# A change to a kernel

A Trainium2 kernel in raw Bass. Each change is traced through the code before it is run; then its result is given, and at the end why.

## The inputs

From the reference program:

~~~python
D_MODEL = 1024
BATCH = 1
SEQ = 512
DEPTH = 1
FOX_HEADS = 4
FOX_HEAD_DIM = D_MODEL // 16
RET_HEADS = 4
RET_HEAD_DIM = D_MODEL // 16
GDN_HEADS = 4
GDN_HEAD_DIM = D_MODEL // 8
FOX_WIDTH = FOX_HEADS * FOX_HEAD_DIM
RET_WIDTH = RET_HEADS * RET_HEAD_DIM
GDN_WIDTH = GDN_HEADS * GDN_HEAD_DIM
D_MIX = FOX_WIDTH + RET_WIDTH + GDN_WIDTH
Q_BLOCK = 128
RET_CHUNK = 128
GDN_CHUNK = 64
CONV_WIDTH = 4
RET_ANGLE_BASE = 10000.0
N_GROUPS = 4
EXPERTS_PER_GROUP = 8
TOP_K_EXPERTS = 2
EXPERT_FF = D_MODEL // 4
NORM_EPS = 1e-6
IN_SPLITS = (FOX_WIDTH, FOX_WIDTH, FOX_WIDTH, FOX_HEADS,
             RET_WIDTH, RET_WIDTH, RET_WIDTH, RET_WIDTH,
             GDN_WIDTH, GDN_WIDTH, GDN_WIDTH, GDN_WIDTH, GDN_HEADS, GDN_HEADS)
D_IN = sum(IN_SPLITS)
kernel_name = "hybrid_fox_retnet_gdn_hmoe"
F32 = jnp.float32
~~~

The reference program's inputs, by name, type and shape:

~~~text
x: float32 [1, 512, 1024]
norm1_w: float32 [1, 1024]
w_in: float32 [1, 1024, 3852]
fox_forget_bias: float32 [1, 4]
gdn_conv_w: float32 [1, 4, 1536]
gdn_a_log: float32 [1, 4]
gdn_dt_bias: float32 [1, 4]
gdn_norm_w: float32 [1, 128]
w_out: float32 [1, 1024, 1024]
norm2_w: float32 [1, 1024]
router_group_w: float32 [1, 1024, 4]
router_group_b: float32 [1, 4]
router_expert_w: float32 [1, 1024, 32]
router_expert_b: float32 [1, 4, 8]
expert_w1: float32 [1, 4, 8, 1024, 256]
expert_w3: float32 [1, 4, 8, 1024, 256]
expert_w2: float32 [1, 4, 8, 256, 1024]
final_norm_w: float32 [1024]
~~~

## The kernel

This version passes the check below. Parts that the changes do not touch are left out, as marked.

~~~python
from contextlib import ExitStack
import math
import numpy as np
import concourse.bass as bass
from concourse import mybir
F32 = mybir.dt.float32
F32R = mybir.dt.float32r
I32 = mybir.dt.int32
U32 = mybir.dt.uint32
ACT = mybir.ActivationFunctionType
ALU = mybir.AluOpType
AX_X = mybir.AxisListType.X
P = 128
D = 1024
S = 512
T = S // P
KC = D // P
HK = KC // 2
NH = 4
HD = 64
GW = NH * P
EPS = 1e-6
NG = 4
EG = 8
NE = NG * EG
FF = 256
CAP = 64
PAIRS = NE // 2
NEG = -1e30
LEVELS = 6
FQ, FK, FV, FFG = 0, 256, 512, 768
RQ, RK, RV, RG = 772, 1028, 1284, 1540
GQ, GK, GV, GZ, GA, GB = 1796, 2308, 2820, 3332, 3844, 3848
WMAX = 260
GROUPS = [("n", "zb", GZ + 260, 260), ("n", "fv", FV, 260),
          ("t", "v0", GV, 256), ("t", "v1", GV + 256, 256), ("t", "k0", GK, 256), ("t", "k1", GK + 256, 256),
          ("t", "q0", GQ, 256), ("t", "q1", GQ + 256, 256),
          ("n", "rq", RQ, 256), ("n", "rk", RK, 256), ("n", "rv", RV, 256), ("n", "za", GZ, 260), ("n", "rg", RG, 256),
          ("t", "fq", FQ, 256), ("t", "fk", FK, 256)]
GIDX = {g[1]: i for i, g in enumerate(GROUPS)}
NIN = len(GROUPS)
NOUT = 4
GR_IN = 2 * NIN
GR = GR_IN + 2 * NOUT
AFTER = {g: [] for g in range(GR_IN)}
for _i in range(NIN):
    AFTER[2 * _i + 1].append(("evac", _i))
AFTER[3].append(("gates",))
AFTER[5].append(("gcum",))
AFTER[6] += [("vt", 0), ("vt", 1)]
AFTER[7].append(("cB",))
AFTER[8] += [("vt", 2), ("vt", 3)]
AFTER[9].append(("sq", 0, 0))
AFTER[11].append(("sq", 0, 1))
AFTER[12].append(("ss", 0))
AFTER[13].append(("sq", 1, 0))
AFTER[15].append(("sq", 1, 1))
AFTER[16] += [("ss", 1), ("kt",)]
AFTER[17] += [("prep", 0), ("prep", 1)]
AFTER[18].append(("xt", 0))
for _i in range(LEVELS):
    AFTER[18 + _i].append(("lv", 0, _i))
AFTER[24] += [("fin", 0), ("prep", 2), ("prep", 3)]
AFTER[25].append(("xt", 1))
for _i in range(LEVELS - 1):
    AFTER[25 + _i].append(("lv", 1, _i))
AFTER[26].append(("silu",))
AFTER[29] += [("lv", 1, LEVELS - 1), ("fin", 1)]
FOX = [(u // T, u % T) for u in range(NH * T)]
KSTEPS = len(FOX) + 2
WS = {3 * n: n for n in range(1, T)}
OO = {3 * n + 1: n for n in range(T)}
RS = {3 * n + 2: n for n in range(NH)}
RO = {3 * n + 3: n for n in range(NH)}
MT = [0, 1, 4, 5, 6, 7, 2, 3]
PW = [S - j * P for j in range(T)]
POFF = [sum(PW[:j]) for j in range(T)]
def tensor_orders():
    a, b = [("par",)] + [("xT", t, i) for t in range(T) for i in range(2)], []
    for g in range(GR_IN):
        if g % 2 == 0:
            kind = GROUPS[g // 2][0]
            a += [("y", g // 2, n) for n in range(T if kind == "n" else 2)]
        for task in AFTER[g]:
            if task[0] == "vt":
                b.append(task)
            elif task[0] == "gcum":
                b.append(task)
            elif task[0] == "cB":
                b += [("cB", h) for h in range(NH)]
            elif task[0] == "ss":
                b.append(task)
            elif task[0] == "kt":
                b += [("kt", h) for h in range(NH)]
            elif task[0] == "prep":
                b += [(n, task[1]) for n in ("gcB", "bB", "KK", "QK")]
            elif task[0] == "xt":
                b += [("XT", 2 * task[1]), ("XT", 2 * task[1] + 1)]
            elif task[0] == "lv":
                _, pr, lv = task
                b += [("Y", 2 * pr, lv), ("Y", 2 * pr + 1, lv)]
                if lv:
                    b += [("UT", 2 * pr, lv), ("UT", 2 * pr + 1, lv)]
                b += [("Xp" if lv < LEVELS - 1 else "Up", 2 * pr + i, lv) for i in range(2)]
            elif task[0] == "fin":
                for t in (2 * task[1], 2 * task[1] + 1):
                    b += [("wT", t), ("u0", t)]
    b += [("rT", i) for i in range(4)]
    for k in range(KSTEPS):
        if k < 16:
            a.append(("fS", k))
        if 1 <= k <= 16:
            a.append(("fT", k - 1))
        if k >= 2:
            a.append(("fO", k - 2))
        if k in WS:
            b.append(("wS", WS[k]))
        if k in OO:
            b.append(("o", OO[k]))
            if OO[k] < T - 1:
                b.append(("Sp", OO[k]))
        if k in RS:
            b += [("rS", RS[k], j) for j in range(T)]
        if k in RO:
            b.append(("rO", RO[k]))
    a += [("mT", c) for c in MT]
    for n in range(NOUT):
        a += [("y", NIN + n, t) for t in range(T)]
    b += [("hT", 0), ("hT", 1), ("lgT",)] + [("hT", c) for c in range(2, KC)] + [("lg",), ("rank",)]
    return a, b
ORDER_A, ORDER_B = tensor_orders()
BANK = {}
for _base, _order in ((0, ORDER_A), (4, ORDER_B)):
    _uses, _at, _held = [0] * 4, 0, None
    for _name in _order:
        if _at % 4 == _held:
            _at += 1
        _b = _at % 4
        BANK[_name] = (_base + _b, _uses[_b])
        _uses[_b] += 1
        if _name == ("lgT",):
            _held = _b
        _at += 1
CONST = {}
_at = 0
for _name, _n in [("ident", P), ("eps", 1), ("eps128", 1), ("ones", P), ("iota", CAP), ("tok1", T), ("thr", 8),
                  ("desc", NE), ("gdesc", NG), ("rankm", P), ("tri", P), ("strict", P), ("negmask", P), ("nM1", P),
                  ("cos", T * 32), ("sin", T * 32), ("nM", LEVELS * P), ("dm", NH * S)]:
    CONST[_name] = (_at, _n)
    _at += _n
NCONST = _at
NSTAY = CONST["tri"][0]
def constant_table():
    c = np.zeros((P, NCONST), np.float32)
    def put(name, v):
        a, n = CONST[name]
        c[:, a:a + n] = np.asarray(v, np.float32).reshape(P, n)
    r = np.arange(P)
    row, col = r[:, None], r[None, :]
    put("tri", row <= col)
    put("rankm", row < col)
    put("ident", row == col)
    put("strict", row < col)
    put("ones", np.ones((P, P)))
    put("negmask", np.where(col > row, NEG, 0.0))
    put("nM1", -((row % 2 == 0) & (col == row + 1)).astype(np.float32))
    lv = []
    for n in range(LEVELS):
        b = 2 << n
        lv.append(-((row // (2 * b) == col // (2 * b)) & (row % (2 * b) >= b) & (col % (2 * b) < b)).astype(np.float32))
    put("nM", np.stack(lv, 1))
    dm = []
    for h in range(NH):
        rel = np.arange(S)[None, :] - row
        dm.append(np.where(rel >= 0, np.exp(np.maximum(rel, 0) * math.log1p(-(2.0 ** (-5 - h)))), 0.0) * HD ** -0.5)
    put("dm", np.stack(dm, 1))
    lin = (np.arange(HD // 2, dtype=np.float32) / np.float32(HD // 2 - 1)).astype(np.float32)
    inv = (np.float32(1.0) / np.power(np.float32(10000.0), lin).astype(np.float32)).astype(np.float32)
    pos = (np.arange(T)[None, :] * P + row).astype(np.float32)
    ang = (pos[:, :, None] * inv[None, None, :]).astype(np.float32).astype(np.float64)
    put("cos", np.cos(ang))
    put("sin", np.sin(ang))
    put("iota", np.tile(np.arange(CAP), (P, 1)))
    put("tok1", pos + 1)
    put("thr", np.tile(np.arange(8) * CAP, (P, 1)))
    put("desc", np.tile(NE - np.arange(NE), (P, 1)))
    put("gdesc", np.tile(NG - np.arange(NG), (P, 1)))
    put("eps", np.full((P, 1), EPS))
    put("eps128", np.full((P, 1), EPS * P))
    return c
def build(nc, consts, x, n1w, w_in, foxb, convw, alog, dtb, gnw, w_out, n2w, rgw, rgb, rew, reb,
          ew1, ew3, ew2, fnw, out):
    KB = 1024
    BASE = 16512
    C0 = 0
    R1 = 17 * KB
    R2 = R1 + 32 * KB
    RM = R2 + 29 * KB
    R7 = RM + 16 * KB
    R8 = R7 + 12 * KB
    R9 = R8 + 12 * KB
    R5 = R9 + 20 * KB
    R4 = R5 + 8 * KB
    R3 = R4 + 20 * KB
    with ExitStack() as ctx:
        def at(name, shape, offset, dt=F32):
            return nc.alloc_sbuf_tensor_at(name, shape, dt, offset=BASE + offset)
        def sem(name):
            return ctx.enter_context(nc.semaphore(name))
        arena = ctx.enter_context(nc.sbuf_tensor("arena", [P, (229344 - BASE) // 4 - 16], F32))
        CT = at("CT", [P, NCONST], C0)
        def const(name, *dims):
            a, n = CONST[name]
            v = CT[:, a:a + n]
            return v if not dims else v.rearrange(dims[0], **dims[1])
        tri, ident, strict, negmask = const("tri"), const("ident"), const("strict"), const("negmask")
        ones, eps = const("ones"), const("eps")
        nM = const("nM", "p (l n) -> p l n", dict(l=LEVELS))
        dm = const("dm", "p (h n) -> p h n", dict(h=NH))
        cosT = const("cos", "p (t n) -> p t n", dict(t=T))
        sinT = const("sin", "p (t n) -> p t n", dict(t=T))
        q0 = 17 * KB - 992
        assert NCONST * 4 <= q0 - 64
        PDT = at("PDT", [P, 4], q0 + 32)
        PAL = at("PAL", [P, 4], q0 + 64)
        PFB = at("PFB", [P, 4], q0 + 96)
        PRB = at("PRB", [P, NG + NE], q0 + 128)
        PCW = at("PCW", [P, 4, 12], q0 + 288)
        PGN = at("PGN", [P, P], q0 + 480)
        assert q0 + 480 + 512 <= R1
        hHi = at("hHi", [P, KC, S], R1, F32R)
        hLo = at("hLo", [P, KC, S], R1 + 16 * KB, F32R)
        gsz = HK * WMAX * 4
        raw = [at(f"raw{i}", [P, HK, WMAX], R2 + i * gsz) for i in range(3)]
        whi = [at(f"whi{i}", [P, HK, WMAX], R2 + (3 + i) * gsz, F32R) for i in range(2)]
        wlo = [at(f"wlo{i}", [P, HK, WMAX], R2 + (5 + i) * gsz, F32R) for i in range(2)]
        assert 7 * gsz <= 29 * KB
        X0 = at("X0", [P, T, D], RM)
        mix = at("mix", [P, T, D], RM)
        rq = at("rq", [P, T, 256], R7)
        rk = at("rk", [P, T, 256], R7 + 4 * KB)
        rv = at("rv", [P, T, 256], R7 + 8 * KB)
        oret = at("oret", [P, T, 256], R7)
        osq = at("osq", [P, T, 256], R7 + 4 * KB)
        fqT = at("fqT", [P, 2, S], R8)
        fkT = at("fkT", [P, 2, S], R8 + 4 * KB)
        fv = at("fv", [P, T, 256], R8 + 8 * KB)
        cB8 = at("cB8", [P, NH, S], R9)
        n1b = at("n1b", [P, D], R9 + 12 * KB)
        PW48 = at("PW48", [4 * 12, P], R9)
        rqs = at("rqs", [P, 16], q0 - 64)
        junk = at("junk", [P, D], R9 + 8 * KB)
        cacc = [at(f"cacc{i}", [P, S], R9 + (8 + 2 * i) * KB) for i in range(2)]
        vS = [at(f"vS{i}", [P, S], R9 + (12 + 2 * i) * KB) for i in range(2)]
        nrm = [at(f"nrm{i}", [P, S], R4 + 2 * i * KB) for i in range(4)]
        rtmp = [at(f"rtmp{i}", [P, T, NH, 32], R9 + (8 + 2 * i) * KB) for i in range(4)]
        Sx = [at(f"Sx{i}", [P, S], R9 + (8 + 2 * i) * KB) for i in range(2)]
        Pf = [at(f"Pf{i}", [P, S], R9 + (12 + 2 * i) * KB) for i in range(2)]
        PT = [at(f"PT{i}", [P, T, P], R9 + (16 + 2 * i) * KB) for i in range(2)]
        small = at("small", [P, 1024], R9 + 16 * KB)
        attnT = at("attnT", [P, T, NH, P], R5)
        def pair(name, slot):
            return [at(f"{name}{i}", [P, NH, P], R4 + (slot * 2 + i) * 2 * KB) for i in range(2)]
        Nm, Xm, Um, Ym, Dm = (pair(n, i) for i, n in enumerate(("Nm", "Xm", "Um", "Ym", "Dm")))
        rqT = at("rqT", [P, 2, S], R4)
        rkT = at("rkT", [P, 2, S], R4 + 4 * KB)
        retP = at("retP", [P, sum(PW)], R4 + 8 * KB)
        St = at("St", [P, NH, P], R4 + 18 * KB)
        qT = at("qT", [P, NH, S], R3)
        kT = at("kT", [P, NH, S], R3 + 8 * KB)
        vb = at("vb", [P, T, NH, P], R3 + 16 * KB)
        kbg = at("kbg", [P, T, NH, P], R3 + 24 * KB)
        ktail = at("ktail", [P, T, NH, P], R3 + 32 * KB)
        gsq = [at(f"gsq{t}", [P, NH, P], R3 + (8 + 2 * t) * KB) for t in range(T)]
        sm0 = -(-(R2 + 7 * gsz) // 32) * 32
        keep = at("keep", [P, 136], sm0)
        assert sm0 + 544 <= RM
        ssx, rx = keep[:, 0:4], keep[:, 4:8]
        egl = keep[:, 8:24]
        mx, nmx, rs, ri = keep[:, 24:40], keep[:, 40:56], keep[:, 56:72], keep[:, 72:88]
        ssn, rn, ssx4 = keep[:, 88:104], keep[:, 104:120], keep[:, 120:136]
        def sml(a, n):
            return small[:, a:a + n]
        GAB = sml(0, 32).rearrange("p (t n) -> p t n", t=T)
        FFT = sml(32, 16).rearrange("p (t n) -> p t n", t=T)
        z8 = sml(48, 32).rearrange("p (t n) -> p t n", t=T)
        az, e8, dd, sv, qv, hv = (sml(80 + 32 * i, 32).rearrange("p (t n) -> p t n", t=T) for i in range(6))
        eb, beta, gg, ea = sml(272, 16), sml(288, 16), sml(304, 16), sml(320, 4)
        cum = sml(336, 48)
        c8, egc, tl, etl, bgc, sp8 = sml(384, 16), sml(400, 16), sml(416, 16), sml(432, 16), sml(448, 16), sml(464, 32)
        sp8 = sp8.rearrange("p (t n) -> p t n", t=T)
        lf, lfc = sml(496, 16), sml(608, 16)
        ssk, ssq, rks, br, bgr, etr = (sml(512 + 16 * i, 16) for i in range(6))
        pb = [ctx.enter_context(nc.psum_tensor(f"bank{i}", [P, 512], F32)) for i in range(8)]
# ... lines 295 to 316 left out
        def psum(name):
            return pb[BANK[name][0]]
        def wait_full(e, name):
            b, n = BANK[name]
            e.wait_ge(full[b], n + 1)
        def wait_read(e, name):
            b, n = BANK[name]
            e.wait_ge(free[b], n + 1)
        def release(ins, name):
            return ins.then_inc(free[BANK[name][0]], 1)
        tcol = {"v0": 8, "v1": 10, "k0": 4, "k1": 6, "q0": 0, "q1": 2}
        CONVN = {"v0": 0, "v1": 2, "k0": 4, "k1": 6, "q0": 8, "q1": 10}
        x2 = at("x2", [P, T, D], R3)
        SLOT = [113 * KB, 65 * KB, 17 * KB]
# ... lines 331 to 338 left out
        fnb = at("fnb", [P, D], SLOT[2])
        rw = at("rw", [P, KC, NG + NE], R3 + 40 * KB)
        n2p = at("n2p", [P, KC], R3 + 40 * KB + KC * (NG + NE) * 4)
        lgs = at("lgs", [P, S], R3 + 38 * KB)
        assert R3 + 40 * KB + KC * (NG + NE + 1) * 4 <= 229344 - BASE
        w13 = [at(f"w13_{i}", [P, 2, 2, KC * FF], W13_AT[i]) for i in range(3)]
        w2 = [at(f"w2_{i}", [P, 2, 2 * D], W2_AT[i]) for i in range(3)]
        xT = at("xT", [P, KC, P], 161 * KB)
        xg = [at(f"xg{i}", [P, D], R3 + (16 + 4 * i) * KB) for i in range(3)]
        oy0 = C0 + -(-NSTAY * 4 // 32) * 32
        oy = [at(f"oy{i}", [P, D], oy0 + 4 * i * KB) for i in range(3)]
        assert oy0 + 12 * KB <= q0
# ... lines 351 to 363 left out
        rv4 = lambda a, n, w: (rtA if n == 0 else rtB)[:, a:a + T * w].rearrange("p (t n) -> p t n", t=T)
        Wt, rank, oh1, oh2, LG = rv4(0, 0, NE), rv4(128, 0, NE), rv4(256, 0, NE), rv4(384, 0, NE), rv4(512, 0, NG + NE)
        r1 = lambda i: rtA[:, 656 + 4 * i:660 + 4 * i]
        gm, gmx, gsum, gp, m1, m2, mm1, e2, den, gate0, gate1, ss2, r2, ssf, rf = (r1(i) for i in range(15))
        ssp = rtA[:, 740:756]
        Mc = rtA[:, 760:760 + (T + 1) * NE]
        cmax = rtA[:, 720:721]
        npf = rtA[:, 721:722]
        npi = at("npi", [P, 1], R3 + 32 * KB + 4 * 736, I32)
        ml, t32, M32, ge = rv4(0, 1, NE), rv4(128, 1, NE), rv4(256, 1, NE), rv4(384, 1, NG)
        goh, gd, pen, t8 = rv4(400, 1, NG), rv4(416, 1, NG), rv4(432, 1, NG), rtB[:, 448:456]
        h2d = nc.dram_tensor("h2d", [S, D], F32, kind="Internal")
        yd = nc.dram_tensor("yd", [2 * S, D], F32, kind="Internal")
# ... lines 377 to 394 left out
        def turned_view(a):
            return a.rearrange("q (c p) -> q p c", c=KC)
        def plain_view(a):
            return a.rearrange("q (p c) -> q p c", c=KC)
        def passes(e, unit, start, stop=None):
# ... lines 400 to 402 left out
            with e.Fori(0, n) as p:
                def of(i, s):
                    n0, n12 = p * 6 + i, p * 5 + i
                    return p * PAIRS + i * 3 + s, i * 3 + s, s, n12 if s else n0, n0 + 1 if s == 2 else n12
                with e.Fori(0, 4) as i:
                    for s in range(3):
                        unit(*of(i, s), 2, True)
                unit(*of(4, 0), 1, True)
                unit(*of(4, 1), 0, True)
                unit(*of(4, 2), 0, True)
                unit(*of(5, 0), 0, False)
                if stop is not None:
                    stop(p)
# ... lines 416 to 420 left out
        def _(sp):
# ... lines 422 to 443 left out
            for dst, src in ((PDT[:, :], dtb[0:1, :].broadcast_to([P, 4])),
                             (PAL[:, :], alog[0:1, :].broadcast_to([P, 4])),
                             (PFB[:, :], foxb[0:1, :].broadcast_to([P, 4])),
                             (PRB[:, 0:NG], rgb[0:1, :].broadcast_to([P, NG])),
                             (PRB[:, NG:], reb.rearrange("a g e -> a (g e)").broadcast_to([P, NE])),
                             (PGN[:, :], gnw[0:1, :].broadcast_to([P, P]))):
                sp.dma_start(dst, src).then_inc(s_par, 16)
# ... lines 451 to 455 left out
            sp.dma_start(n2p[:, :], n2w[0].rearrange("(c p) -> p c", p=P),
                         allow_slow_non_contiguous=True).then_inc(s_rw, 16)
            sp.dma_start(rw[:, :, 0:NG], rgw[0].rearrange("(c p) g -> p c g", p=P)).then_inc(s_rw, 16)
            sp.dma_start(rw[:, :, NG:], rew[0].rearrange("(c p) g -> p c g", p=P)).then_inc(s_rw, 16)
            def pick(q):
                return bass.ds(q * 2, 2) if not isinstance(q, int) else slice(2 * q, 2 * q + 2)
            def load_w1(q, s):
                sp.dma_start(w13[s][:, :, 0, :], w1v[pick(q)].rearrange("e p n -> p e n")).then_inc(w1_full[s], 16)
            def load_w3(q, s):
                sp.dma_start(w13[s][:, :, 1, :], w3v[pick(q)].rearrange("e p n -> p e n")).then_inc(w3_full[s], 16)
            def load_w2(q, s):
                sp.dma_start(w2[s][:, :, :], w2v[pick(q)].rearrange("e p n -> p e n")).then_inc(w2_full[s], 16)
            def load(U, q, s, behind=3):
                sp.wait_ge(gate_full, U - behind + 2)
                load_w1(q, s)
                sp.wait_ge(up_full, U - behind + 2)
                load_w3(q, s)
                sp.wait_ge(slots_freed, U + 4 - behind)
                load_w2(q, s)
# ... lines 475 to 522 left out
        def _(pe):
            order = {0: list(ORDER_A), 1: list(ORDER_B)}
            def begin(name):
                b, n = BANK[name]
                assert order[b // 4].pop(0) == name, name
                if n:
                    pe.wait_ge(free[b], n)
                return pb[b]
            def end(ins, name):
                ins.then_inc(full[BANK[name][0]], 1)
            def granule(g):
# ... lines 534 to 538 left out
                for b in range(T if kind == "n" else 2):
# ... lines 540 to 544 left out
                    for c in range(HK):
# ... lines 546 to 556 left out
                        for i, (l, r) in enumerate(terms):
                            m = pe.matmul(o, l, r, start=(kc == 0 and i == 0), stop=(kc == KC - 1 and i == 2),
                                          skip_group_check=True)
                    if half == 1:
                        end(m, name)
                if half == 0:
                    m.then_inc(half_used, 1)
            def four(name, f):
                ps = begin(name)
                for h in range(NH):
                    o = ps[:, h * P:(h + 1) * P]
                    m = f(h, o)
                end(m, name)
            def mm(o, l, r):
                return pe.matmul(o, l, r, start=True, stop=True)
            def task(k):
                if k[0] == "vt":
                    h = k[1]
                    pe.wait_ge(silu_done, h + 1)
                    four(k, lambda t, o: pe.transpose(o, vS[h % 2][:, t * P:(t + 1) * P], ident))
                elif k[0] == "gcum":
                    pe.wait_ge(gates_done, 1)
                    ps = begin(k)
                    mm(ps[:, 0:16], tri, gg)
                    mm(ps[:, 16:32], ones, gg)
                    pe.matmul(ps[:, 32:48], tri, lf, start=True, stop=False)
                    end(pe.matmul(ps[:, 32:48], ones, lfc, start=False, stop=True), k)
                elif k[0] == "cB":
                    pe.wait_ge(cum_done, 2)
                    for h in range(NH):
                        four(("cB", h), lambda t, o: mm(o, c8[:, 4 * t + h:4 * t + h + 1].broadcast_to([P, P]), ident))
                elif k[0] == "ss":
                    ps = begin(k)
                    for h in range(NH):
                        pe.wait_ge(sq_done, NH * k[1] + h + 1)
                        for t in range(T):
                            m = mm(ps[:, 4 * t + h:4 * t + h + 1], nrm[h][:, t * P:(t + 1) * P], ones[:, 0:1])
                    end(m, k)
                elif k[0] == "kt":
                    for h in range(NH):
                        four(("kt", h), lambda t, o: pe.transpose(o, kT[:, h, t * P:(t + 1) * P], ident))
                elif k[0] == "prep":
                    t = k[1]
                    tk = slice(t * P, (t + 1) * P)
                    pe.wait_ge(rk_done, 1)
                    four(("gcB", t), lambda h, o: mm(o, cum[:, 4 * t + h:4 * t + h + 1].broadcast_to([P, P]), ident))
                    four(("bB", t), lambda h, o: mm(o, br[:, 4 * t + h:4 * t + h + 1].broadcast_to([P, P]), ident))
                    four(("KK", t), lambda h, o: mm(o, kT[:, h, tk], kT[:, h, tk]))
                    four(("QK", t), lambda h, o: mm(o, kT[:, h, tk], qT[:, h, tk]))
                elif k[0] == "xt":
                    for t in (2 * k[1], 2 * k[1] + 1):
                        pe.wait_ge(uinit, t + 1)
                        four(("XT", t), lambda h, o: pe.transpose(o, Um[t % 2][:, h, :], ident))
                elif k[0] == "lv":
                    _, pr, lv = k
                    for i in range(2):
                        t = 2 * pr + i
                        wait_read(pe, ("Xp", t, lv - 1) if lv else ("XT", t))
                        four(("Y", t, lv), lambda h, o: mm(o, Nm[i][:, h, :], Xm[i][:, h, :]))
                    if lv:
                        for i in range(2):
                            four(("UT", 2 * pr + i, lv), lambda h, o: pe.transpose(o, Xm[i][:, h, :], ident))
                    for i in range(2):
                        t = 2 * pr + i
                        wait_read(pe, ("Y", t, lv))
                        if lv:
                            wait_read(pe, ("UT", t, lv))
                        if lv < LEVELS - 1:
                            four(("Xp", t, lv), lambda h, o: mm(o, Um[i][:, h, :], Ym[i][:, h, :]))
                        else:
                            four(("Up", t, lv), lambda h, o: mm(o, Ym[i][:, h, :], Um[i][:, h, :]))
                elif k[0] == "fin":
                    for i in range(2):
                        t = 2 * k[1] + i
                        wait_read(pe, ("Up", t, LEVELS - 1))
                        pe.wait_ge(kt_done, NH)
                        four(("wT", t), lambda h, o: mm(o, kbg[:, t, h, :], Um[i][:, h, :]))
                        four(("u0", t), lambda h, o: mm(o, Um[i][:, h, :], vb[:, t, h, :]))
            pe.wait_ge(s_const, 16)
            pe.wait_ge(s_cw, 16)
            name = ("par",)
            end(pe.transpose(begin(name)[:, 0:48], PW48[:, :], ident[0:48, 0:48]), name)
            for t in range(T):
                pe.wait_ge(xn_done, t + 1)
                for i in range(2):
                    four(("xT", t, i), lambda c, o: pe.transpose(o, X0[:, t, (4 * i + c) * P:(4 * i + c + 1) * P], ident))
            for g in range(GR_IN):
                granule(g)
                for k in AFTER[g]:
                    task(k)
            for i in range(4):
                src = rq if i < 2 else rk
                pe.wait_ge(rot_done, 1 if i < 2 else 2)
                four(("rT", i), lambda t, o: pe.transpose(o, src[:, t, (i % 2) * P:(i % 2 + 1) * P], ident))
            pe.wait_ge(y_copied, 6)
            for k in range(KSTEPS):
                if k < 16:
                    h, t = FOX[k]
                    hp = slice((h % 2) * HD, (h % 2) * HD + HD)
                    name = ("fS", k)
                    ps = begin(name)
                    w = (t + 1) * P
                    pe.matmul(ps[:, 0:w], fqT[hp, h // 2, t * P:(t + 1) * P], fkT[hp, h // 2, 0:w], start=True, stop=False)
                    end(pe.matmul(ps[:, t * P:w], ident, negmask, start=False, stop=True), name)
                if 1 <= k <= 16:
                    h, t = FOX[k - 1]
                    name = ("fT", k - 1)
                    pe.wait_ge(pf_ready, k)
                    ps = begin(name)
                    for j in range(t + 1):
                        m = pe.transpose(ps[:, j * P:(j + 1) * P], Pf[(k - 1) % 2][:, j * P:(j + 1) * P], ident)
                    end(m, name)
                if k >= 2:
                    h, t = FOX[k - 2]
                    name = ("fO", k - 2)
                    wait_read(pe, ("fT", k - 2))
                    ps = begin(name)
                    for j in range(t + 1):
                        m = pe.matmul(ps[:, 0:HD], PT[(k - 2) % 2][:, j, :], fv[:, j, h * HD:(h + 1) * HD],
                                      start=(j == 0), stop=(j == t))
                    end(m, name)
                if k in WS:
                    n = WS[k]
                    wait_read(pe, ("Sp", n - 1))
                    four(("wS", n), lambda h, o: mm(o, kbg[:, n, h, :], St[:, h, :]))
                if k in OO:
                    n = OO[k]
                    name = ("o", n)
                    ps = begin(name)
                    wait_read(pe, ("wS", n) if n else ("u0", 0))
                    wait_read(pe, ("QK", n))
                    for h in range(NH):
                        o = ps[:, h * P:(h + 1) * P]
                        if n:
                            pe.matmul(o, qT[:, h, n * P:(n + 1) * P], St[:, h, :], start=True, stop=False)
                        m = pe.matmul(o, attnT[:, n, h, :], vb[:, n, h, :], start=(n == 0), stop=True)
                    end(m, name)
                    if n < T - 1:
                        four(("Sp", n), lambda h, o: mm(o, ktail[:, n, h, :], vb[:, n, h, :]))
                if k in RS:
                    n = RS[k]
                    hp = slice((n % 2) * HD, (n % 2) * HD + HD)
                    for i in range(4):
                        wait_read(pe, ("rT", i))
                    for j in range(T):
                        name = ("rS", n, j)
                        ps = begin(name)
                        end(mm(ps[:, 0:PW[j]], rkT[hp, n // 2, j * P:(j + 1) * P], rqT[hp, n // 2, j * P:S]), name)
                if k in RO:
                    n = RO[k]
                    name = ("rO", n)
                    ps = begin(name)
                    for j in range(T):
                        wait_read(pe, ("rS", n, j))
                    for t in range(T):
                        for j in range(t + 1):
                            c0 = POFF[j] + (t - j) * P
                            m = pe.matmul(ps[:, t * HD:(t + 1) * HD], retP[:, c0:c0 + P],
                                          rv[:, j, n * HD:(n + 1) * HD], start=(j == 0), stop=(j == t))
                    end(m, name)
            for c in MT:
                if c == 2:
                    pe.wait_ge(mixr_done, 1)
                elif c == 0:
                    for u in range(12, 16):
                        wait_read(pe, ("fO", u))
                elif c >= 4:
                    pe.wait_ge(mixg_done, c - 3)
                four(("mT", c), lambda t, o: pe.transpose(o, mix[:, t, c * P:(c + 1) * P], ident))
            for c in MT[-4:]:
                wait_read(pe, ("mT", c))
            def turn_x2(n):
                for c in (2 * n, 2 * n + 1):
                    for t in range(T):
                        wait_read(pe, ("y", NIN + n, t))
                    four(("hT", c), lambda t, o: pe.transpose(o, x2[:, t, c * P:(c + 1) * P], ident))
            def logits(n):
                ps = begin(("lgT",)) if n == 0 else psum(("lgT",))
                if n == 0:
                    pe.wait_ge(rw_ready, 1)
                for c in (2 * n, 2 * n + 1):
                    b, used = BANK[("hT", c)]
                    pe.wait_ge(free[b], used + 1)
                    m = pe.matmul(ps[0:NG + NE, :], rw[:, c, :], x2T[:, c, :], start=(c == 0), stop=(c == KC - 1),
                                  skip_group_check=True)
                if n < NOUT - 1:
                    m.then_inc(lg_used, 1)
                else:
                    end(m, ("lgT",))
            for n in range(NOUT):
                granule(GR_IN + 2 * n)
# ... lines 748 to 757 left out
            for t in range(T):
                m = pe.transpose(ps[:, t * (NG + NE):(t + 1) * (NG + NE)], lgs[0:NG + NE, t * P:(t + 1) * P],
                                 ident[0:NG + NE, 0:NG + NE])
            end(m, ("lg",))
            pe.wait_ge(m_done, 1)
            name = ("rank",)
            ps = begin(name)
            pe.matmul(ps[:, 0:T * NE], const("rankm"), rtB[:, 256:256 + T * NE], start=True, stop=False)
            pe.wait_ge(m_done, 2)
            pe.matmul(ps[:, 0:T * NE], ones, Mc[:, 0:T * NE], start=False, stop=True)
            end(mm(ps[:, T * NE:(T + 1) * NE], ones, Mc[:, T * NE:(T + 1) * NE]), name)
            def indices(U):
                pe.wait_ge(sel_ready, U + 1)
                pe.wait_ge(idx_ready, U + 1)
                for t in range(T):
                    m = pe.matmul(pb[0][:, 0:1], selw[:, t, :, :], ones[:, 0:1], start=(t == 0), stop=(t == T - 1))
                m.then_inc(idx_full, 1)
            def turn(U, s, use):
                pe.wait_ge(gathered[s], use * 16 + 16)
                pe.wait_ge(xt_ready, U + 1)
                for c in range(KC):
                    m = pe.transpose(pb[1 + c // 4][:, (c % 4) * P:(c % 4 + 1) * P], xg[s][:, c * P:(c + 1) * P], ident)
                m.then_inc(xt_full, 1)
            def start(p):
                indices(p * PAIRS)
                indices(p * PAIRS + 1)
                turn(p * PAIRS, 0, p * 6)
                indices(p * PAIRS + 2)
            def unit(U, q, s, use, nuse, ahead, more):
                pe.wait_ge(xt_ready, U + 2)
                for half, (weights_in, bank, bank_read) in enumerate(((w1_full, 3, sa_ready), (w3_full, 7, hid_ready))):
                    pe.wait_ge(weights_in[s], use * 16 + 16)
                    pe.wait_ge(bank_read, U + 1)
                    for c in range(KC):
                        for e in range(2):
                            r = slice(e * CAP, (e + 1) * CAP)
                            m = pe.matmul(pb[bank][r, 0:FF], xT[:, c, r], w13[s][:, e, half, c * FF:(c + 1) * FF],
                                          start=(c == 0), stop=(c == KC - 1), skip_group_check=True)
                    if half == 0:
                        m.then_inc(gate_full, 1)
# ... lines 798 to 802 left out
                for c in range(2):
                    m = pe.transpose(pb[4][:, c * P:(c + 1) * P], hid[:, c, :], ident)
                m.then_inc(ht_full, 1)
                if ahead:
# ... lines 807 to 811 left out
                for n in range(2):
                    for c in range(2):
                        for e in range(2):
                            r = slice(e * CAP, (e + 1) * CAP)
                            m = pe.matmul(pb[5 + n][r, :], hidT[:, c, r],
                                          w2[s][:, e, c * D + n * 512:c * D + (n + 1) * 512],
                                          start=(c == 0), stop=(c == 1), skip_group_check=True)
                m.then_inc(slots_freed, 1)
            passes(pe, unit, start)
        def weight_high(e, g):
            w = 256 if g >= GR_IN else GROUPS[g // 2][3]
            e.wait_ge(raw_full[g % 3], 16 * (g // 3 + 1))
            if g >= 2:
                n = (g - 2) // 2
                if g % 2 == 0:
                    e.wait_ge(half_used, n + 1)
                else:
                    wait_full(e, ("y", n, (T if n >= NIN or GROUPS[n][0] == "n" else 2) - 1))
            e.activation(whi[g % 2][:, :, 0:w], raw[g % 3][:, :, 0:w], ACT.Copy).then_inc(whi_done, 1)
        @block.scalar
        def _(act):
            cnt = [0]
            def link(ins):
                cnt[0] += 1
                ins.then_inc(act_self, 1)
                act.wait_ge(act_self, cnt[0])
# ... lines 838 to 909 left out
            def task(k):
# ... lines 911 to 929 left out
                elif k[0] == "ss" and k[1] == 1:
                    act.wait_ge(ss_read, 2)
                    act.activation(rks, ssk, ACT.Sqrt, bias=eps)
                    act.activation(rqs[:, :], ssq, ACT.Sqrt, scale=float(P), bias=const("eps128")).then_inc(root_done, 1)
                elif k[0] == "prep":
                    t = k[1]
# ... lines 936 to 1013 left out
            def squares_and_columns(n):
                for t in range(T):
                    wait_read(act, ("y", NIN + n, t))
                    link(act.activation(sqj[:, :], x2[:, t, n * 256:(n + 1) * 256], ACT.Square,
                                        accum_out=ssp[:, 4 * t + n:4 * t + n + 1]))
                if n == NOUT - 1:
                    act.sem_inc(ssp_done, 1)
                for c in (2 * n, 2 * n + 1):
                    name = ("hT", c)
                    wait_full(act, name)
                    release(act.activation(x2T[:, c, :], psum(name)[:, :], ACT.Copy), name)
# ... lines 1025 to 1033 left out
            wait_full(act, name)
            release(act.activation(lgs[0:NG + NE, :], psum(name)[0:NG + NE, :], ACT.Copy), name)
            act.wait_ge(r2_done, 1)
            for t in range(T // 2, T):
# ... lines 1038 to 1044 left out
            def turned(U):
                act.wait_ge(xt_full, U + 2)
                act.wait_ge(up_full, U + 1)
                act.activation(xT[:, 0:4, :], pb[1][:, :].rearrange("p (c n) -> p c n", n=P), ACT.Copy)
                act.activation(xT[:, 4:8, :], pb[2][:, :].rearrange("p (c n) -> p c n", n=P), ACT.Copy).then_inc(xt_ready, 1)
            def unit(U, q, s, use, nuse, ahead, more):
                act.wait_ge(gate_full, U + 2)
                act.activation(sa[:, :], pb[3][:, 0:FF], ACT.Silu).then_inc(sa_ready, 1)
                act.wait_ge(ht_full, U + 2)
                act.activation(hidT[:, :, :], pb[4][:, 0:2 * P].rearrange("p (c n) -> p c n", n=P), ACT.Copy).then_inc(ht_ready, 1)
                if more:
                    turned(U + 1)
                act.wait_ge(slots_freed, U + 4)
                act.wait_ge(scattered[s], use * 16 + 16)
                act.activation(oy[s][:, 512:D], pb[6][:, :], ACT.Copy).then_inc(oyB, 1)
# ... lines 1060 to 1070 left out
        def _(pool):
            cnt = [0]
            def link(ins):
                cnt[0] += 1
                ins.then_inc(pool_self, 1)
                pool.wait_ge(pool_self, cnt[0])
            def weight_low(g):
                w = 256 if g >= GR_IN else GROUPS[g // 2][3]
                pool.wait_ge(whi_done, g + 1)
                pool.tensor_tensor(wlo[g % 2][:, :, 0:w], raw[g % 3][:, :, 0:w], whi[g % 2][:, :, 0:w].bitcast(F32),
                                   ALU.subtract).then_inc(wlo_done, 1)
            def bc(m):
                return m.unsqueeze(1).broadcast_to([P, NH, P])
            weight_low(0)
            weight_low(1)
            def task(k):
                if k[0] == "prep":
# ... lines 1088 to 1090 left out
                    pool.wait_ge(d_exp, t + 1)
                    pool.tensor_tensor(Ym[i][:, :, :], Dm[i][:, :, :], bc(strict), ALU.mult).then_inc(ds_ready, 1)
                    pool.tensor_tensor(Dm[i][:, :, :], Dm[i][:, :, :], bc(tri), ALU.mult).then_inc(di_ready, 1)
                    wait_full(pool, ("QK", t))
                    pool.tensor_tensor(qT[:, :, tk], qT[:, :, tk], Xm[i][:, :, :], ALU.mult).then_inc(qg_ready, 1)
                    wait_read(pool, ("bB", t))
                    link(pool.tensor_tensor(Ym[i][:, :, :], Nm[i][:, :, :], bc(const("nM1")), ALU.mult))
                    pool.tensor_tensor(Um[i][:, :, :], Ym[i][:, :, :], bc(ident), ALU.add).then_inc(uinit, 1)
                elif k == ("evac", GIDX["rv"]):
                    rotary(rq, 1)
# ... lines 1101 to 1135 left out
            for g in range(GR_IN, GR - 2):
                weight_low(g + 2)
                if g == GR_IN + 2:
                    pool.wait_ge(s_rw, 48)
                    pool.tensor_tensor(rw[:, :, :], rw[:, :, :], n2p[:, :].unsqueeze(2).broadcast_to([P, KC, NG + NE]),
                                       ALU.mult).then_inc(rw_ready, 1)
            for k in range(3):
# ... lines 1143 to 1149 left out
            def gather(U, s, turned):
                pool.wait_ge(idx_ready, U + 2)
                pool.wait_ge(xt_full, turned + 1)
                pool.sem_inc(pool_step, 1)
                pool.indirect_dma_start(xg[s][:, :], None, h2d.ap()[:, :],
                                        bass.IndirectOffsetOnAxis(ap=tok_i[s][:, 0:1].bitcast(U32), axis=0),
                                        bounds_check=S - 1, oob_is_err=False).then_inc(gathered[s], 16)
            def unit(U, q, s, use, nuse, ahead, more):
                if ahead:
                    gather(U + 3, s, U + 1)
                pool.wait_ge(oyA, U + 2)
                pool.wait_ge(oyB, U + 2)
                pool.sem_inc(pool_step, 1)
                pool.indirect_dma_start(yd.ap()[:, :],
                                        bass.IndirectOffsetOnAxis(ap=dst_i[s][:, 0:1].bitcast(U32), axis=0),
                                        oy[s][:, :], None, bounds_check=2 * S - 1, oob_is_err=False).then_inc(scattered[s], 16)
            def start(p):
                for k in range(3):
                    gather(p * PAIRS + k, k, p * PAIRS)
# ... lines 1169 to 1174 left out
        def _(dve):
            cnt = [0]
            def link(ins):
                cnt[0] += 1
                ins.then_inc(dve_self, 1)
                dve.wait_ge(dve_self, cnt[0])
            def v4(name):
                return psum(name)[:, :].rearrange("p (h n) -> p h n", h=NH)
# ... lines 1183 to 1326 left out
                    def update(name, dst, in1, op):
                        wait_full(dve, name)
                        release(dve.tensor_tensor(dst, v4(name), in1, op), name)
# ... lines 1330 to 1441 left out
            for t in range(T):
                j = dve.scalar_tensor_tensor(out=LG[:, t, :], in0=psum(name)[:, t * (NG + NE):(t + 1) * (NG + NE)],
                                             scalar=r2[:, t:t + 1], in1=PRB[:, :], op0=ALU.mult, op1=ALU.add)
            link(j)
            def top(src, desc, mx_, one, scratch, n):
                b = lambda a: a.unsqueeze(2).broadcast_to([P, T, n])
                link(dve.tensor_reduce(mx_, src, AX_X, ALU.max))
                link(dve.tensor_tensor(scratch, src, b(mx_), ALU.is_equal))
                link(dve.tensor_tensor(scratch, scratch, desc.unsqueeze(1).broadcast_to([P, T, n]), ALU.mult))
                link(dve.tensor_reduce(gmx, scratch, AX_X, ALU.max))
                link(dve.tensor_tensor(one, scratch, b(gmx), ALU.is_equal))
            gl, el = LG[:, :, 0:NG], LG[:, :, NG:]
            top(gl, const("gdesc"), gm, goh, ge, NG)
            dve.tensor_tensor(gd, gl, gm.unsqueeze(2).broadcast_to([P, T, NG]), ALU.subtract).then_inc(rexp_in, 1)
            link(dve.tensor_scalar(pen, goh, -1.0, -NEG, ALU.add, ALU.mult))
            e4 = lambda a: a.rearrange("p t (g e) -> p t g e", g=NG)
            for t in range(T):
                j = dve.tensor_tensor(ml[:, t, :].rearrange("p (g e) -> p g e", g=NG),
                                      el[:, t, :].rearrange("p (g e) -> p g e", g=NG),
                                      pen[:, t, :].unsqueeze(2).broadcast_to([P, NG, EG]), ALU.add)
            link(j)
            top(ml, const("desc"), m1, oh1, t32, NE)
            link(dve.scalar_tensor_tensor(out=ml, in0=oh1, scalar=3 * NEG, in1=ml, op0=ALU.mult, op1=ALU.add))
            top(ml, const("desc"), m2, oh2, t32, NE)
            dve.tensor_tensor(mm1, m2, m1, ALU.subtract).then_inc(rexp_in, 1)
            dve.tensor_tensor(M32, oh1, oh2, ALU.add).then_inc(m_done, 1)
            mcv = Mc.rearrange("p (t n) -> p t n", n=NE)
            dve.wait_ge(m_done, 1)
            dve.memset(mcv[:, 0, :], 0.0)
# ... lines 1471 to 1475 left out
            j.then_inc(m_done, 1)
            link(dve.tensor_tensor(t32, M32, const("tok1").unsqueeze(2).broadcast_to([P, T, NE]), ALU.mult))
            dve.scalar_tensor_tensor(out=Wt, in0=oh2, scalar=float(S), in1=t32, op0=ALU.mult, op1=ALU.add)
            dve.wait_ge(rexp_done, 1)
# ... lines 1480 to 1487 left out
            wait_full(dve, name)
            dve.tensor_copy(rank, psum(name)[:, 0:T * NE].rearrange("p (t n) -> p t n", t=T))
            link(dve.tensor_reduce(cmax, psum(name)[:, T * NE:(T + 1) * NE], AX_X, ALU.max))
            link(dve.tensor_scalar(t8, const("thr"), cmax, None, ALU.is_lt))
            link(dve.tensor_reduce(npf, t8, AX_X, ALU.add))
            for one_ahead in (idx_full, idx_ready, xt_full, xt_ready, gate_full, sa_ready, up_full, hid_ready, ht_full, ht_ready, oyA, oyB):
                dve.sem_inc(one_ahead, 1)
            dve.tensor_copy(npi[:, :], npf).then_inc(route_done, 1)
            def one_hots(U, q):
                dve.wait_ge(idx_full, U + 1)
                ev = lambda a: a[:, :, bass.ds(q * 2, 2)] if not isinstance(q, int) else a[:, :, 2 * q:2 * q + 2]
                b = lambda a: ev(a).unsqueeze(3).broadcast_to([P, T, 2, CAP])
                it = const("iota").unsqueeze(1).broadcast_to([P, 2 * T, CAP]).rearrange("p (t e) n -> p t e n", t=T)
                link2(dve.tensor_tensor(sel[:, :, :, :], it, b(rank), ALU.is_equal), U * 3 + 1)
                dve.tensor_tensor(selw[:, :, :, :], sel[:, :, :, :], b(Wt), ALU.mult).then_inc(sel_ready, 1)
            def entries(U, q, s, turned):
                dve.wait_ge(idx_full, U + 2)
                link2(dve.tensor_scalar(emp[:, :], pb[0][:, 0:1], 0.0, 4.0 * 2 * S, ALU.is_equal, ALU.mult), U * 3 + 2)
                link2(dve.scalar_tensor_tensor(out=col(dsts, q), in0=pb[0][:, 0:1], scalar=-1.0, in1=emp[:, :],
                                               op0=ALU.add, op1=ALU.add), U * 3 + 3)
                dve.wait_ge(xt_full, turned + 1)
                dve.tensor_scalar(tok_i[s][:, :], col(dsts, q), (S - 1) | (4 * S), None, ALU.bitwise_and).then_inc(idx_ready, 1)
            def link2(ins, n):
                ins.then_inc(loop_self, 1)
                dve.wait_ge(loop_self, n)
            def col(a, q):
                return a[:, bass.ds(q, 1)] if not isinstance(q, int) else a[:, q:q + 1]
            def unit(U, q, s, use, nuse, ahead, more):
# ... lines 1516 to 1526 left out
                dve.wait_ge(scattered[s], use * 16 + 16)
                dve.tensor_copy(dst_i[s][:, :], col(dsts, q))
                dve.tensor_copy(oy[s][:, 0:512], pb[5][:, :]).then_inc(oyA, 1)
            def stop(p):
                dve.tensor_scalar(rank, rank, -float(CAP), None, ALU.add).then_inc(next_rank, 1)
                dve.wait_ge(next_rank, p + 1)
            def start(p):
                for k in range(3):
                    one_hots(p * PAIRS + k, k)
                    entries(p * PAIRS + k, k, k, p * PAIRS)
                one_hots(p * PAIRS + 3, 3)
            passes(dve, unit, start, stop)
            def root(t):
                dve.wait_ge(ssf_done, 2 * t + 2)
                dve.reciprocal(rf[:, t:t + 1], ssf[:, t:t + 1]).then_inc(rf_done, 1)
# ... lines 1542 to 1555 left out
_INS = ["x", "norm1_w", "w_in", "fox_forget_bias", "gdn_conv_w", "gdn_a_log", "gdn_dt_bias", "gdn_norm_w", "w_out",
        "norm2_w", "router_group_w", "router_group_b", "router_expert_w", "router_expert_b",
        "expert_w1", "expert_w3", "expert_w2", "final_norm_w"]
_OUTS = [((1, S, D), "float32")]
def kernel(**inputs):
    import numpy as _np
    import concourse.bacc as _bacc
    from concourse import mybir as _mybir
    from concourse.bass_utils import run_bass_kernel_spmd as _run
    nc = _bacc.Bacc("TRN2", target_bir_lowering=False, num_devices=1)
    table = constant_table()
    arrays = {"const_dram": table}
    args = [nc.dram_tensor("const_dram", table.shape, _mybir.dt.from_np(table.dtype), kind="ExternalInput").ap()]
    for name in _INS:
        a = _np.ascontiguousarray(inputs[name])
        arrays[f"in_{name}_dram"] = a
        args.append(nc.dram_tensor(f"in_{name}_dram", a.shape, _mybir.dt.from_np(a.dtype), kind="ExternalInput").ap())
    for i, (shape, dtype) in enumerate(_OUTS):
        dt = _mybir.dt.from_np(_np.dtype(dtype))
        args.append(nc.dram_tensor(f"out_{i}_dram", shape, dt, kind="ExternalOutput").ap())
    build(nc, *args)
# ... lines 1577 to 1579 left out
~~~

## The check

Each version is built for the chip and then run in the instruction-level simulator with its race detector on. The run must end, and the outputs must be finite and agree with the reference within bounds. A version can fail by a data race, a semaphore race, a deadlock, NaN or inf, wrong values, a read of memory that it has not written, or a refusal by the build. The simulator fills memory that was never written with NaN and refuses most reads of bytes that still belong to an earlier tile.

## Change 1, to the kernel above

~~~diff
--- before.py
+++ after.py
@@ -5,6 +5,7 @@
 from concourse import mybir
 F32 = mybir.dt.float32
 F32R = mybir.dt.float32r
+BF16 = mybir.dt.bfloat16
 I32 = mybir.dt.int32
 U32 = mybir.dt.uint32
 ACT = mybir.ActivationFunctionType
@@ -144,7 +145,7 @@
 CONST = {}
 _at = 0
 for _name, _n in [("ident", P), ("eps", 1), ("eps128", 1), ("ones", P), ("iota", CAP), ("tok1", T), ("thr", 8),
-                  ("desc", NE), ("gdesc", NG), ("rankm", P), ("tri", P), ("strict", P), ("negmask", P), ("nM1", P),
+                  ("desc", NE), ("gdesc", NG), ("pad", 6), ("rankm", P), ("tri", P), ("strict", P), ("negmask", P), ("nM1", P),
                   ("cos", T * 32), ("sin", T * 32), ("nM", LEVELS * P), ("dm", NH * S)]:
     CONST[_name] = (_at, _n)
     _at += _n
@@ -162,7 +163,8 @@
     put("ident", row == col)
     put("strict", row < col)
     put("ones", np.ones((P, P)))
-    put("negmask", np.where(col > row, NEG, 0.0))
+    bits = np.concatenate([np.where(col > row, NEG, 0.0), row == col], 1).astype(np.float32).view(np.uint32) >> 16
+    put("negmask", bits.astype(np.uint16).view(np.float32))
     put("nM1", -((row % 2 == 0) & (col == row + 1)).astype(np.float32))
     lv = []
     for n in range(LEVELS):
@@ -213,7 +215,8 @@
             a, n = CONST[name]
             v = CT[:, a:a + n]
             return v if not dims else v.rearrange(dims[0], **dims[1])
-        tri, ident, strict, negmask = const("tri"), const("ident"), const("strict"), const("negmask")
+        tri, ident, strict = const("tri"), const("ident"), const("strict")
+        maskb = at("maskb", [P, 2, P], C0 + 4 * CONST["negmask"][0], BF16)
         ones, eps = const("ones"), const("eps")
         nM = const("nM", "p (l n) -> p l n", dict(l=LEVELS))
         dm = const("dm", "p (h n) -> p h n", dict(h=NH))
@@ -657,7 +660,7 @@
                     ps = begin(name)
                     w = (t + 1) * P
                     pe.matmul(ps[:, 0:w], fqT[hp, h // 2, t * P:(t + 1) * P], fkT[hp, h // 2, 0:w], start=True, stop=False)
-                    end(pe.matmul(ps[:, t * P:w], ident, negmask, start=False, stop=True), name)
+                    end(pe.matmul(ps[:, t * P:w], maskb[:, 1, :], maskb[:, 0, :], start=False, stop=True), name)
                 if 1 <= k <= 16:
                     h, t = FOX[k - 1]
                     name = ("fT", k - 1)
~~~

### Trace

1. Hunks in order.
 - `BF16` is added as a dtype name.
 - `CONST` gains `("pad", 6)` between `gdesc` and `rankm`, which moves the columns of every later entry.
 - `constant_table` packs two bf16 matrices into the 128 fp32 columns of `negmask`.
 - In `build`, the variable `negmask` goes and `maskb` [128, 2, 128] bf16 is placed over those columns of `CT`.
 - The second matmul of `("fS", k)` takes `maskb[:, 1, :]` and `maskb[:, 0, :]`. Its bank, semaphore and output columns do not change.

2. Offsets after the pad, in fp32 columns: ident 0, eps 128, eps128 129, ones 130, iota 258, tok1 322, thr 326, desc 334, gdesc 366, pad 370, rankm 376, tri 504, strict 632, negmask 760, nM1 888, cos 1016, sin 1144, nM 1272, dm 2040, end 4088. Does the table still fit? `q0` = 17408 - 992 = 16416, and `assert NCONST * 4 <= q0 - 64` compares 16352 with 16352, so it holds with equality. `rqs` begins at `q0 - 64` = 16352, the first byte after `dm`: no overlap.

3. `NSTAY` becomes 504 (it was 498). `oy0` rounds 2016 up to a multiple of 32 and gives 2016; before, 1992 also rounded to 2016. `rankm`, which the router needs, ends at byte 504*4 = 2016, exactly where `oy[0]` starts. The later 12 KiB end at 14304, below `q0`. The `oy` buffers do cover the bytes of `maskb` (3040 to 3551), but `oy` is an output of the expert units. The PE reaches `passes(pe, unit, start)` only after the fox loop, and `oyA` and `oyB` copies follow `slots_freed`, which PE raises there.

4. The pad itself is never `put`, so it stays zero from `np.zeros`, and no printed line reads it. All other constants are taken through `CONST[name]`, hence move together on the host and in SBUF.

5. Does the packing give the right bits? The concatenation is [128, 256], cast to fp32, viewed as uint32 and shifted by 16: each value is the upper half of its fp32 word. `astype(np.uint16)` leaves a contiguous [128, 256], and `view(np.float32)` gives [128, 128]. `put` does `reshape(P, n)` with n = 128, which matches. 1.0 becomes 0x3F80, exact; -1e30 becomes 0xF149, truncated to within one percent.

6. Could a packed word be NaN as fp32? Two masked neighbours form 0xF149F149, one masked upper neighbour 0xF1490000, an even diagonal element 0x00003F80, an odd one 0x3F800000. All are finite; the third is subnormal. The only fp32 handling is a same-dtype host assignment; no arithmetic is applied to those words in the printed lines. The line loading `CT` is among the lines left out, so its exact split cannot be read; `CT` and `const_dram` are both fp32, so no cast is called for.

7. Geometry of `maskb`: 2*128*2 = 512 bytes per partition, the same as 128 fp32 columns. It starts at 16512 + 3040 = 19552 = 611*32, so it is aligned for bf16 and to 32 bytes; without the pad 754*4 = 3016 would not be a multiple of 32. Slice 0 is bf16 0 to 127, the mask; slice 1 is 128 to 255, the identity. The bytes are written under `CT` and read under `maskb`: written bytes, ordered for PE just as for the old reads of these columns.

8. Operands: stationary bf16 [128, 128] and moving bf16 [128, 128], both SBUF, dim 0 over partitions, output fp32 PSUM. `lhsT.T @ rhs` is identity times mask, so the orientation matches the former `ident, negmask`. Both operands share one dtype. The identity is symmetric, and products with 0 are zero, with no inf.

9. Accumulation, k = 0: h=0, t=0, w=128; the first matmul starts columns 0:128, the second adds to 0:128. k = 6: h=1, t=2, hp 64:128, w=384, the mask goes to 256:384. k = 15: t=3, w=512, mask at 384:512. Is a bf16 addition after an fp32 start a hazard? The Trainium skill's PSUM page says a matmul without `first_mm` adds where the bit is set, and accumulation is fp32; the operand dtype does not enter. All added columns were written by the first matmul. MATMULs finish in program order on PE, so `end` on the second still marks both complete.

10. Values: masked scores become about -1e30 instead of exactly that, and exponentiate to zero; unmasked scores get an exact 0. Rows keep their diagonal entry, so the maximum is real.

11. Does a stale `negmask` name remain? The printed code used it only in the replaced matmul. The left-out parts cannot be read on this point.

12. Weighing: no semaphore or bank use changes, the space closes exactly, and the bits are right. The riskiest new access is the bf16 read of `CT` bytes through `maskb`; the offset `C0 + 4 * CONST["negmask"][0]` with the pad and the order kept from the old reads close it. The residue is an unseen use of `negmask` or a builder rule. The forecast is that the version passes.

Verdict before the run: it passes the check (chance of passing: 90 in 100).

### Result

The version read memory that it had not written, or went out of bounds.

~~~text
RuntimeError: Attempt to read data for sbuf tensor maskb_50 (id: 8) accessed memory that's potentially conflicting with
  - CT_49 (line 209, 
~~~

## Trying a fix

The message names a read through maskb_50 (id 8) of SBUF bytes conflicting with CT_49; line 209 belongs to CT_49, and the text is cut after it. The change allocates `maskb` with `at("maskb", ...)` over byte 3040 of the 16352-byte `CT`, 512 bytes long. No printed instruction writes through `maskb`: its bytes likely arrive only in the left-out load of `CT`. The first fox score unit, `("fS", 0)`, then reads `maskb[:, 1, :]` and `maskb[:, 0, :]` under a tensor that has written none of them. The bytes exist and are ordered, but they still belong to `CT`. A repair has to keep one owner while giving the matmul a bf16 view. Reinterpreting the `negmask` slice of `CT` does this without a copy, space or semaphore. The other printed bitcasts already reinterpret slices of their own tensors.

~~~diff
--- before.py
+++ after.py
@@ -217,5 +217,5 @@
             return v if not dims else v.rearrange(dims[0], **dims[1])
         tri, ident, strict = const("tri"), const("ident"), const("strict")
-        maskb = at("maskb", [P, 2, P], C0 + 4 * CONST["negmask"][0], BF16)
+        maskb = const("negmask").bitcast(BF16).rearrange("p (s n) -> p s n", s=2)
         ones, eps = const("ones"), const("eps")
         nM = const("nM", "p (l n) -> p l n", dict(l=LEVELS))
~~~

The 128 fp32 columns become 256 bf16 elements of `CT` itself, split as mask 0 to 127 and identity 128 to 255, so the read stays with the tensor that was loaded. The space total and every count are unchanged. The new risk is the size change from 4 to 2 bytes: both printed uses of `bitcast` keep the element size, so the build might refuse it or keep 128 elements. That leaves passing likely, but not certain. Chance of passing: 79 in 100.

The patched version passed the check.

The run confirms that a view of `CT` is accepted, with its 4-to-2-byte size change. It only quiets the check: on a chip, where the patched version was not run, the same bytes would be read. All of the packing stays, and no overlap is lost. The forecast's "both printed uses of `bitcast`" is false: there are three, on `whi`, `tok_i` and `dst_i`. That the bytes arrive by the left-out load was a guess, marked likely.

## Why change 1 failed

The rule that decides the case is the check's own: most reads of bytes that still belong to an earlier tile are refused, and this one was. Before the change the matmul took `const("negmask")`, a slice of the loaded tensor, so reader and owner were the same. A wait orders time and does not change the owner. By the Trainium skill's SBUF page an operand is a start address and step/count pairs, so a chip knows no tensor name.

The trace in hindsight. Step 7 went wrong. It states the deciding fact, "The bytes are written under `CT` and read under `maskb`", and then treats being written and ordered as enough. Its "just as for the old reads of these columns" overlooks that the old `negmask` was a slice of `CT`.

The check's sentence on bytes of an earlier tile would have decided it before the run. The code's habit of taking a view where one buffer is read in another dtype points the same way, as in `whi[g % 2][:, :, 0:w].bitcast(F32)` and `tok_i[s][:, 0:1].bitcast(U32)`.

Step 12 picked the right access as riskiest but closed it with offset and order, neither of which bears on ownership. The sums in steps 2 and 7 hold: `NCONST` 4088, 16352 bytes, and 19552 = 611*32.

To carry over. When a change reads existing bytes through a newly allocated tensor at the same address, in another dtype or the same, check that the bytes read are written under that new name before the first read. Correct bytes, alignment and a semaphore wait do not satisfy a checker that tracks which tensor owns them; a `bitcast` view of the written tensor did here.
